# Re-timing the DRAM staging of the attention mask and relative-position tables around the first head pair

A Trainium2 kernel in Tile, reviewed for correctness before it was run.

## The reference

~~~python
import jax, jax.numpy as jnp
from jax import lax
import numpy as np
D_MODEL = 1024
BATCH = 1
SEQ = 1024
DEPTH = 1
GRID_W = 64
CTX_LEN = 256
D_BRANCH = D_MODEL // 2
NA_HEAD_DIM = 64
NA_HEADS = D_BRANCH // NA_HEAD_DIM
WIN_ROWS = 8
WIN_COLS = 16
Q_COLS = 16
BAND_COLS = min(Q_COLS + WIN_COLS, GRID_W)
SHORT_CONV_W = 3
CONF_CONV_W = 31
N_BRANCH = 3
EPS = 1e-6
NEG_INF = -1e30
A_Q = 0 * D_BRANCH
A_K = 1 * D_BRANCH
A_V = 2 * D_BRANCH
A_Z = 3 * D_BRANCH
B_B = 4 * D_BRANCH
B_C = 5 * D_BRANCH
B_V = 6 * D_BRANCH
B_Z = 7 * D_BRANCH
C_GLU = 8 * D_BRANCH
C_Z = 10 * D_BRANCH
GATES = 11 * D_BRANCH
D_IN = GATES + N_BRANCH * D_MODEL
kernel_name = 'hybrid_na_shortconv_conformer_dit'
def rms_norm(x, g):
    x32 = x.astype(jnp.float32)
    y = x32 * lax.rsqrt(jnp.mean(x32 * x32, axis=-1, keepdims=True) + EPS)
    return (y * g.astype(jnp.float32)).astype(x.dtype)
def layer_norm(x, g, b):
    x32 = x.astype(jnp.float32)
    mu = jnp.mean(x32, axis=-1, keepdims=True)
    var = jnp.mean(jnp.square(x32 - mu), axis=-1, keepdims=True)
    y = (x32 - mu) * lax.rsqrt(var + EPS) * g.astype(jnp.float32) + b.astype(jnp.float32)
    return y.astype(x.dtype)
def dw_conv(x, w):
    k = w.shape[0]
    return lax.conv_general_dilated(
        x, w[:, None, :].astype(x.dtype), window_strides=(1,),
        padding=[((k - 1) // 2, k // 2)],
        dimension_numbers=('NWC', 'WIO', 'NWC'),
        feature_group_count=x.shape[-1])
def modulate(x, cond, norm_g, w_ada, b_ada):
    shift, scale, gate = jnp.split(jax.nn.silu(cond) @ w_ada + b_ada, 3, axis=-1)
    if cond.ndim == 2:
        shift, scale, gate = shift[:, None], scale[:, None], gate[:, None]
    return rms_norm(x, norm_g) * (1 + scale) + shift, gate
def heads(t):
    return t.reshape(t.shape[:-1] + (NA_HEADS, NA_HEAD_DIM))
def na_query(z, qn_g):
    return rms_norm(heads(z[..., A_Q:A_K]), qn_g) * NA_HEAD_DIM ** -0.5
def na_kv(zkv, kn_g):
    return rms_norm(heads(zkv[..., :D_BRANCH]), kn_g), heads(zkv[..., D_BRANCH:])
def neighbourhood_attention(q, k, v, kc, vc, rpb):
    bsz, seq, n_h, hd = q.shape
    rows = seq // GRID_W
    win_r = min(WIN_ROWS, rows)
    n_cb = GRID_W // Q_COLS
    qg = q.reshape(bsz, rows, n_cb, Q_COLS, n_h, hd)
    kg = k.reshape(bsz, rows, GRID_W, n_h, hd)
    vg = v.reshape(bsz, rows, GRID_W, n_h, hd)
    qcol = jnp.arange(GRID_W).reshape(n_cb, Q_COLS)
    col_start = jnp.clip(qcol - WIN_COLS // 2, 0, GRID_W - WIN_COLS)
    band_start = jnp.clip(jnp.arange(n_cb) * Q_COLS - WIN_COLS // 2, 0, GRID_W - BAND_COLS)
    band_cols = band_start[:, None] + jnp.arange(BAND_COLS)
    rel = band_cols[:, None, :] - col_start[:, :, None]
    col_valid = (rel >= 0) & (rel < WIN_COLS)
    dcol = jnp.clip(band_cols[:, None, :] - qcol[:, :, None], -(WIN_COLS - 1), WIN_COLS - 1) + WIN_COLS - 1
    n_loc = win_r * BAND_COLS
    def row_block(r):
        rs = jnp.clip(r - win_r // 2, 0, rows - win_r)
        q_r = lax.dynamic_index_in_dim(qg, r, axis=1, keepdims=False)
        k_r = lax.dynamic_slice_in_dim(kg, rs, win_r, axis=1)
        v_r = lax.dynamic_slice_in_dim(vg, rs, win_r, axis=1)
        kb = k_r[:, :, band_cols]
        vb = v_r[:, :, band_cols]
        s_loc = jnp.einsum('bcqhd,brcmhd->bhcqrm', q_r, kb).astype(jnp.float32)
        drow = rs + jnp.arange(win_r) - r + WIN_ROWS - 1
        bias = jnp.transpose(rpb[:, drow][:, :, dcol], (0, 2, 3, 1, 4))
        s_loc = jnp.where(col_valid[:, :, None, :], s_loc + bias.astype(jnp.float32), NEG_INF)
        s_ctx = jnp.einsum('bcqhd,blhd->bhcql', q_r, kc).astype(jnp.float32)
        s = jnp.concatenate([s_loc.reshape(bsz, n_h, n_cb, Q_COLS, n_loc), s_ctx], axis=-1)
        p = jax.nn.softmax(s, axis=-1).astype(v.dtype)
        p_loc = p[..., :n_loc].reshape(bsz, n_h, n_cb, Q_COLS, win_r, BAND_COLS)
        p_ctx = p[..., n_loc:]
        return (jnp.einsum('bhcqrm,brcmhd->bcqhd', p_loc, vb)
                + jnp.einsum('bhcql,blhd->bcqhd', p_ctx, vc))
    out = lax.map(row_block, jnp.arange(rows))
    return jnp.moveaxis(out, 0, 1).reshape(bsz, seq, n_h * hd)
def context_attention(qc, kc, vc):
    s = jnp.einsum('blhd,bmhd->bhlm', qc, kc).astype(jnp.float32)
    p = jax.nn.softmax(s, axis=-1).astype(vc.dtype)
    o = jnp.einsum('bhlm,bmhd->blhd', p, vc)
    return o.reshape(o.shape[:2] + (NA_HEADS * NA_HEAD_DIM,))
def short_conv_branch(z, w_conv):
    bg, cg, val, gz = z[..., B_B:B_C], z[..., B_C:B_V], z[..., B_V:B_Z], z[..., B_Z:C_GLU]
    return bg * dw_conv(cg * val, w_conv) * jax.nn.silu(gz)
def conformer_branch(z, w_conv, b_conv, ln_g, ln_b):
    a, g = z[..., C_GLU:C_GLU + D_BRANCH], z[..., C_GLU + D_BRANCH:C_Z]
    u = dw_conv(a * jax.nn.sigmoid(g), w_conv) + b_conv
    u = jax.nn.silu(layer_norm(u, ln_g, ln_b))
    return u * jax.nn.silu(z[..., C_Z:GATES])
def merge_branches(z, ya, yb, yc, w_out_a, w_out_b, w_out_c, w_o):
    ga, gb, gc = jnp.split(jax.nn.sigmoid(z[..., GATES:]), N_BRANCH, axis=-1)
    m = ga * (ya @ w_out_a) + gb * (yb @ w_out_b) + gc * (yc @ w_out_c)
    return m @ w_o
def hybrid_layer(x, xc, c, c_ctx, lp, update_ctx):
    h, gate = modulate(x, c, lp['norm_g'], lp['w_ada'], lp['b_ada'])
    hc, gate_c = modulate(xc, c_ctx, lp['norm_g'], lp['w_ada'], lp['b_ada'])
    z = h @ lp['w_in']
    if update_ctx:
        zc = hc @ lp['w_in']
        kc, vc = na_kv(zc[..., A_K:A_Z], lp['k_norm_g'])
    else:
        kc, vc = na_kv(hc @ lp['w_in'][:, A_K:A_Z], lp['k_norm_g'])
    q = na_query(z, lp['q_norm_g'])
    k, v = na_kv(z[..., A_K:A_Z], lp['k_norm_g'])
    ya = neighbourhood_attention(q, k, v, kc, vc, lp['rpb']) * jax.nn.silu(z[..., A_Z:B_B])
    yb = short_conv_branch(z, lp['conv_short_w'])
    yc = conformer_branch(z, lp['conv_conf_w'], lp['conv_conf_b'], lp['ln_conf_g'], lp['ln_conf_b'])
    x = x + gate * merge_branches(z, ya, yb, yc, lp['w_out_a'], lp['w_out_b'], lp['w_out_c'], lp['w_o'])
    if update_ctx:
        qc = na_query(zc, lp['q_norm_g'])
        yac = context_attention(qc, kc, vc) * jax.nn.silu(zc[..., A_Z:B_B])
        ybc = short_conv_branch(zc, lp['conv_short_w'])
        ycc = conformer_branch(zc, lp['conv_conf_w'], lp['conv_conf_b'], lp['ln_conf_g'], lp['ln_conf_b'])
        xc = xc + gate_c * merge_branches(zc, yac, ybc, ycc, lp['w_out_a'], lp['w_out_b'], lp['w_out_c'], lp['w_o'])
    return x, xc
def setup_inputs(seed: int = 0) -> dict:
    key = jax.random.key(seed)
    ks = jax.random.split(key, 20)
    def nrm(k, shape, scale):
        return jax.random.normal(k, shape, jnp.float32) * scale
    return {
        'x': nrm(ks[0], (BATCH, SEQ, D_MODEL), 1.0),
        'c': nrm(ks[1], (BATCH, D_MODEL), 1.0),
        'ctx': nrm(ks[2], (BATCH, CTX_LEN, D_MODEL), 1.0),
        'c_ctx': nrm(ks[3], (D_MODEL,), 1.0),
        'norm_g': 1.0 + nrm(ks[4], (DEPTH, D_MODEL), 0.05),
        'w_ada': nrm(ks[5], (DEPTH, D_MODEL, 3 * D_MODEL), D_MODEL ** -0.5),
        'b_ada': nrm(ks[6], (DEPTH, 3 * D_MODEL), 0.02),
        'w_in': nrm(ks[7], (DEPTH, D_MODEL, D_IN), D_MODEL ** -0.5),
        'q_norm_g': 1.0 + nrm(ks[8], (DEPTH, NA_HEAD_DIM), 0.05),
        'k_norm_g': 1.0 + nrm(ks[9], (DEPTH, NA_HEAD_DIM), 0.05),
        'rpb': nrm(ks[10], (DEPTH, NA_HEADS, 2 * WIN_ROWS - 1, 2 * WIN_COLS - 1), 0.1),
        'conv_short_w': nrm(ks[11], (DEPTH, SHORT_CONV_W, D_BRANCH), SHORT_CONV_W ** -0.5),
        'conv_conf_w': nrm(ks[12], (DEPTH, CONF_CONV_W, D_BRANCH), CONF_CONV_W ** -0.5),
        'conv_conf_b': nrm(ks[13], (DEPTH, D_BRANCH), 0.02),
        'ln_conf_g': 1.0 + nrm(ks[14], (DEPTH, D_BRANCH), 0.05),
        'ln_conf_b': nrm(ks[15], (DEPTH, D_BRANCH), 0.02),
        'w_out_a': nrm(ks[16], (DEPTH, D_BRANCH, D_MODEL), D_BRANCH ** -0.5),
        'w_out_b': nrm(ks[17], (DEPTH, D_BRANCH, D_MODEL), D_BRANCH ** -0.5),
        'w_out_c': nrm(ks[18], (DEPTH, D_BRANCH, D_MODEL), D_BRANCH ** -0.5),
        'w_o': nrm(ks[19], (DEPTH, D_MODEL, D_MODEL), D_MODEL ** -0.5),
    }
def reference(x, c, ctx, c_ctx, norm_g, w_ada, b_ada, w_in, q_norm_g, k_norm_g, rpb,
              conv_short_w, conv_conf_w, conv_conf_b, ln_conf_g, ln_conf_b,
              w_out_a, w_out_b, w_out_c, w_o):
    xc = ctx
    for l in range(DEPTH):
        lp = {
            'norm_g': norm_g[l], 'w_ada': w_ada[l], 'b_ada': b_ada[l], 'w_in': w_in[l],
            'q_norm_g': q_norm_g[l], 'k_norm_g': k_norm_g[l], 'rpb': rpb[l],
            'conv_short_w': conv_short_w[l], 'conv_conf_w': conv_conf_w[l],
            'conv_conf_b': conv_conf_b[l], 'ln_conf_g': ln_conf_g[l], 'ln_conf_b': ln_conf_b[l],
            'w_out_a': w_out_a[l], 'w_out_b': w_out_b[l], 'w_out_c': w_out_c[l], 'w_o': w_o[l],
        }
        x, xc = hybrid_layer(x, xc, c, c_ctx, lp, update_ctx=(l < DEPTH - 1))
    return x
_drawn_inputs = setup_inputs
def setup_inputs(seed=0):
    import zlib
    import numpy as np
    out = dict(_drawn_inputs(seed))
    spreads = {}
    factors = {'ctx': 3.369,
     'q_norm_g': 8.0,
     'k_norm_g': 8.0,
     'rpb': 49.503,
     'conv_conf_b': 8.0,
     'ln_conf_g': 7.172,
     'ln_conf_b': 27.228}
    for name, (base, spread) in spreads.items():
        noise = np.random.default_rng([zlib.crc32(name.encode()), seed]).standard_normal(out[name].shape)
        drawn = base * np.exp(spread * noise) if base else spread * noise
        out[name] = __import__('jax').numpy.asarray(drawn.astype(out[name].dtype))
    for name, factor in factors.items():
        out[name] = (out[name] * factor).astype(out[name].dtype)
    return out
~~~

## The kernel before

This version passed the check below.

Parts that the change does not touch are left out, as marked.

~~~python
from contextlib import ExitStack
import concourse.bass as bass
import concourse.tile as tile
from concourse import mybir
from concourse._compat import with_exitstack
from concourse.masks import make_identity
F32 = mybir.dt.float32
F32R = mybir.dt.float32r
BF16 = mybir.dt.bfloat16
AF = mybir.ActivationFunctionType
ALU = mybir.AluOpType
AX = mybir.AxisListType
PSUM = bass.MemoryType.PSUM
DRAM = bass.MemoryType.DRAM
P = 128
D = 1024
KT = 8
S = 1024
L = 256
EPS = 1e-6
HD = 64
IMG_W = 48
TYPE_OFF = (0, 288, 672)
MASK_N = 960
QB = 8
SPAN = 384
KINDS = ((TYPE_OFF[1], 3, 0, 0), (TYPE_OFF[0], 2, 0, SPAN), (TYPE_OFF[2] + 96, 2, 8, SPAN + 256))
FIRST_COL = (0, 8, 0)
BIAS_AT = (SPAN, 0, SPAN + 256)
SLOTS = 20
WARM = 10
NT = 2
ROWS = 15
LAG = 3
EARLY = 6
RAW1 = 6
CTX_AT = (8, 3, 3, 3)
CTX_ROWS = {5: 4, 4: 5, 3: 6, 2: 7, 1: 7, 0: 7}
@with_exitstack
def tile_hybrid(ctx: ExitStack, tc, x, xT, cx, cond, crow, ng, w_ada, b_ada, wqkv, wz,
# ... lines 41 to 43 left out
    cst = ctx.enter_context(tc.tile_pool(name="cst", bufs=1))
    hp_pool = ctx.enter_context(tc.tile_pool(name="hT", bufs=1, reuse_waits="tile"))
    edge = ctx.enter_context(tc.tile_pool(name="edge", bufs=1, side="right"))
    edge.tile([P, 32], F32, name="edge")
    rp = ctx.enter_context(tc.tile_pool(name="rp", bufs=6, side="right"))
    wctx = ExitStack()
    wp = wctx.enter_context(tc.tile_pool(name="w", bufs=9, side="right"))
    dram = ctx.enter_context(tc.tile_pool(name="dram", bufs=1, space=DRAM))
    mctx = ExitStack()
    ps_m = mctx.enter_context(tc.tile_pool(name="ps_m", bufs=2, space=PSUM))
    ps_q = mctx.enter_context(tc.tile_pool(name="ps_q", bufs=1, space=PSUM))
    small = cst.tile([P, 56], F32, name="pad0")
    ident = cst.tile([P, P], F32, name="ident")
    make_identity(nc, ident)
    ones = cst.tile([P, P], F32, name="ones")
    pool.memset(ones, 1.0)
    half_neg = cst.tile([P, 8], F32, name="half_neg")
    pool.memset(half_neg, -0.5)
    def const(src, shape, name):
        t = cst.tile(shape, F32, name=name)
        nc.sync.dma_start(t, src)
        return t
    def rsqrt_mean(dst, ss, n, k):
        pool.tensor_scalar(out=dst, in0=ss, scalar1=1.0 / n, scalar2=EPS, op0=ALU.mult, op1=ALU.add)
        state["pow"] = pool.tensor_tensor(out=dst, in0=dst, in1=half_neg[:, :k], op=ALU.pow)
    def split_chunk(src, n, lo_eng, raw=None):
        wp = state["wp"]
        if raw is None:
            raw = wp.tile([P, 384], F32, tag="wr", name="wr", bufs=3)
            nc.sync.dma_start(raw[:, :n], src)
        hi = wp.tile([P, 384], F32R, tag="wh", name="wh")
        act.copy(hi[:, :n], raw[:, :n])
        lo = wp.tile([P, 384], F32R, tag="wl", name="wl")
# ... lines 77 to 94 left out
    vd = [dram.tile([S, P], F32, name=f"vd{i}") for i in range(4)]
    yad = [dram.tile([P, S], F32, name=f"yad{i}") for i in range(4)]
    ud = [dram.tile([P, S], F32, name=f"ud{i}") for i in range(4)]
    zad = [dram.tile([P, S], F32, name=f"zad{i}") for i in range(4)]
    zbd = [dram.tile([P, S], F32, name=f"zbd{i}") for i in range(4)]
    ysd = [[dram.tile([P, S], F32, name=f"ysd{i}{h}") for h in range(2)] for i in range(4)]
    zcd = [dram.tile([P, S], F32, name=f"zcd{i}") for i in range(4)]
    cvd = [dram.tile([P, S], F32, name=f"cvd{i}") for i in range(4)]
    gd = [dram.tile([P, S], F32, name=f"gd{i}") for i in range(3 * KT)]
    td = [[dram.tile([P, 512], F32, name=f"td{i}{j}") for j in range(4)] for i in range(4)]
    ZA, BG, CG, BV, BZ, CA, CGL, CZ, GT = 0, 4, 8, 12, 16, 20, 24, 28, 32
    B512 = [slice(0, 512), slice(512, 1024)]
    state = {"wp": wp}
    qg8 = cst.tile([P, 1], F32, name="qg8")
    kgn = cst.tile([P, 1], F32, name="kgn")
    def qkv(hp, w=None, cts=None, first=(), psc=None, mid=None):
        w = w or qkv_weights(hp)
        qT = a1.tile([P, QB, P], F32, tag="qT", name="qT")
        kT = a1.tile([P, 8, P], F32, tag="kT", name="kT")
        kcT = a1.tile([P, L], F32, tag="kcT", name="kcT")
        tms = []
        def image(ts):
            for t in ts:
                sl = slice(t * P, (t + 1) * P)
                if t < len(first):
                    ps = first[t]
                else:
                    ps = ps_m.tile([P, 512], F32, tag="m", name="ps")
                    mm3(ps[:, :384], [(hcols(0, k, sl), hcols(1, k, sl), w[k][0], w[k][1]) for k in range(KT)])
                tm = a1.tile([P, 256], F32, tag="tm", name="tm", bufs=5)
                raw = a1.tile([P, 384], F32, tag="raw", name="raw", bufs=3)
                act.copy(raw, ps[:, :384])
                norm(raw[:, :256], tm, 4)
                nc.scalar.dma_start(vd[hp][sl, :], raw[:, 256:])
                tms.append(tm)
                if t % 4 == 3:
                    hf = t // 4
                    ps = ps_q.tile([P, 512], F32, tag="q", name="psq")
                    v = ps.rearrange("p (j r c) -> p r j c", j=8, r=8, c=8)
                    for i in range(4):
                        pe.transpose(out=v[:, 2 * i : 2 * i + 2], in_=tms[i][:, :P], identity=ident)
                    act.activation(qT[:, :, hf * HD : hf * HD + HD], ps.rearrange("p (j n) -> p j n", j=8), AF.Identity, scale=qg8)
                    ps = ps_q.tile([P, 512], F32, tag="q", name="psk")
                    v = ps.rearrange("p (j r c) -> p r j c", j=8, r=8, c=8)
                    for i in range(4):
                        pe.transpose(out=v[:, 2 * i : 2 * i + 2], in_=tms[i][:, P:], identity=ident)
                    act.activation(kT[:, :, hf * HD : hf * HD + HD], ps.rearrange("p (j n) -> p j n", j=8), AF.Identity, scale=kgn)
                    tms.clear()
        def values():
            vb = a1.tile([P, 8, P], F32, tag="vb", name="vb")
            vsrc = vd[hp].rearrange("(r j c) d -> j r c d", r=16, j=8, c=8)
            for j in range(8):
                nc.sync.dma_start(vb[:, j, :], vsrc[j])
            return vb
        def context():
            if not state["vc"]:
                a1.tile([P, 2 * L], F32R, tag="cht", name="cht", bufs=4)
            state["vc"] = 1
            vc = [a1.tile([P, 2, P], F32R, tag=f"vc{h}", name="vc") for h in range(2)]
            pc = psc or [ps_m.tile([P, 512], F32, tag="m", name="psc"), ps_q.tile([P, 512], F32, tag="q", name="psc")]
            for k in range(KT):
                if cts:
                    cht = cts[k // 2][:, k % 2]
                else:
                    cht = a1.tile([P, 2 * L], F32R, tag="cht", name="cht", bufs=4)
                    nc.sync.dma_start(cht.bitcast(F32), chd[k])
                wh, wl = w[k][0][:, 128:384], w[k][1][:, 128:384]
                for t in range(2):
                    o = pc[t][:, :256]
                    a, b = cht[:, t * P : t * P + P], cht[:, L + t * P : L + t * P + P]
                    pe.matmul(o, a, wh, start=k == 0, stop=False)
                    pe.matmul(o, a, wl, start=False, stop=False)
                    pe.matmul(o, b, wh, start=False, stop=k == KT - 1)
            pst_ = ps_q.tile([P, 512], F32, tag="q", name="pskc")
            raws = []
            for t in range(2):
                tm = a1.tile([P, 256], F32, tag="tm", name="tmc", bufs=5)
                raw = a1.tile([P, 384], F32, tag="raw", name="rawc", bufs=3)
                act.copy(raw[:, :256], pc[t][:, :256])
                norm(raw[:, :P], tm[:, :P], 2)
                pe.transpose(out=pst_[:, t * P : (t + 1) * P], in_=tm[:, :P], identity=ident)
                raws.append(raw)
            state["kc"] = state["pow"], state["red"], state["sq"]
            act.activation(kcT, pst_[:, :L], AF.Identity, scale=kgn)
            for t, raw in enumerate(raws):
                for h in range(2):
                    hs = slice(h * HD, h * HD + HD)
                    hi, lo = vc[h][:, t, hs], vc[h][:, t, HD - h * HD : P - h * HD]
                    src = raw[:, P + h * HD : P + h * HD + HD]
                    act.copy(hi, src)
                    with tc.issue_after(state["kc"][0].ins):
                        pool.tensor_tensor(out=lo, in0=src, in1=hi.bitcast(F32), op=ALU.subtract)
            return vc
        if mid:
            image(range(8))
            mid()
            vc = context()
        else:
            image(range(CTX_AT[hp]))
            vc = context()
            image(range(CTX_AT[hp], 8))
        vb = values()
        state[hp] = (qT, kT, kcT, vb, vc)
    def norm(ps, dst, n):
        sq = a1.tile([P, 256], F32, tag="sqh", name="sqh", bufs=1)
        state["sq"] = act.activation(sq[:, : n * HD], ps, AF.Square)
        ss = cst.tile([P, 4], F32, tag="ssh", name="ssh", bufs=3)
        state["red"] = dve.tensor_reduce(out=ss[:, :n], in_=sq[:, : n * HD].rearrange("p (h d) -> p h d", d=HD), axis=AX.X, op=ALU.add)
        rsqrt_mean(ss[:, :n], ss[:, :n], HD, n)
        dve.tensor_tensor(out=dst.rearrange("p (h d) -> p h d", d=HD), in0=ps.rearrange("p (h d) -> p h d", d=HD),
                          in1=ss[:, :n].rearrange("p (h o) -> p h o", o=1).broadcast_to([P, n, HD]), op=ALU.mult)
    hlf = [[hp_pool.tile([P, 2, 512], F32R, name=f"ha{k}") for k in range(KT)]]
    def hcols(part, k, sl):
        o = sl.start // 512
        return hlf[o][k][:, part, sl.start - o * 512 : sl.stop - o * 512]
    chd = dram.tile([KT, P, 2 * L], F32, name="chd")
    def tmp(name="tmp"):
        return rp.tile([P, 512], F32, tag="tmp", name=name)
    mkd = dram.tile([P, 672], F32, name="mkd")
    rpd = dram.tile([8, P, 12, IMG_W], F32, name="rpd")
    def eight_columns():
        for hf in range(2):
            hs = slice(hf * HD, hf * HD + HD)
            o = 0
            for src, j, c0, _ in KINDS:
                at_ = mkd[hs, o : o + j * 96].rearrange("(r c) n -> r c n", c=8)
                nc.sync.dma_start(at_, mask[hf].rearrange("(r c) n -> r c n", c=16)[:, c0 : c0 + 8, src : src + j * 96])
                o += j * 96
            for head in range(8):
                to = rpd[head, hs].rearrange("(r c) k m -> r c (k m)", c=8)
                k0 = (4 - 4 * hf) * IMG_W
                nc.sync.dma_start(to, rpbs[head].rearrange("(r c) k m -> r c (k m)", c=16)[:, :8, k0 : k0 + 12 * IMG_W])
    a1ctx = ExitStack()
    a1 = a1ctx.enter_context(tc.tile_pool(name="a1", bufs=1))
    A_t = cst.tile([P, KT, 2], F32, name="A_t")
    state["vc"] = 0
    B_t = cst.tile([P, KT, 2], F32, name="B_t")
    def glu(i, load=None):
        for _ in glu_steps(i, load):
            pass
    def glu_steps(i, load=None):
        sg = []
        load = load or (lambda src: load_w(src, KT, pool))
        w = load(wz[CGL + i])
        for b in range(2):
            ps = ps_m.tile([P, 512], F32, tag="m", name="gps")
            mm3(ps, [(w[k][0], w[k][1], hcols(0, k, B512[b]), hcols(1, k, B512[b])) for k in range(KT)])
            t = tmp("flt")
            act.activation(t, ps, AF.Sigmoid)
            sg.append(t)
        yield
        w = load(wz[CA + i])
        for b in range(2):
            ps = ps_m.tile([P, 512], F32, tag="m", name="aps")
            mm3(ps, [(w[k][0], w[k][1], hcols(0, k, B512[b]), hcols(1, k, B512[b])) for k in range(KT)])
            dve.tensor_tensor(out=sg[b], in0=ps, in1=sg[b], op=ALU.mult)
            nc.sync.dma_start(ud[i][:, B512[b]], sg[b])
    with tc.tile_pool(name="st", bufs=1) as st, tc.tile_pool(name="ps_t", bufs=1, space=PSUM) as pst:
        zr = rp.tile([P, 512], F32R, tag="tmp", name="zr")
        dve.tensor_copy(zr, half_neg[:, 0:1].broadcast_to([P, 512]))
        warm = pst.tile([P, 512], F32, tag="t", name="warm", bufs=NT)
        for i in range(WARM):
            pe.matmul(warm, zr[:, :P], zr, start=True, stop=True)
        def row4k(name, dt=F32):
            return st.tile([P, D], dt, tag="row", name=name, bufs=ROWS)
        def four(t):
# ... lines 261 to 264 left out
        sig = cst.tile([P, KT, 2], F32, name="sig")
        act.activation(sig, cond_t, AF.Sigmoid)
        dve.tensor_tensor(out=cond_t, in0=cond_t, in1=sig, op=ALU.mult)
        def silu_rows(i):
            r = st.tile([P, D], F32, name=("sc", "sc1")[i])
            for h in range(2):
                ps = pst.tile([P, 512], F32, tag="t", name="c_ps", bufs=NT)
# ... lines 272 to 278 left out
        def load_w_ada(k):
            ws = []
            for j in (1, 0):
                w = four(hp_pool.tile([P, D], F32, tag=f"hb{7 - 2 * k - j}", name="wada") if 2 * k + j < EARLY else row4k("wada"))
# ... lines 283 to 288 left out
        def normed(xt, eng=dve):
            sq = st.tile([P, 2, 2, 256], BF16, tag="sq", name="sq")
            n = state["x"] = state.get("x", -1) + 1
            ss, rs = small[:, n : n + 1], small[:, 10 + n : 11 + n]
            act.activation(sq, xt, AF.Square, accum_out=ss)
# ... lines 294 to 299 left out
        def modulated(k, tiles, i, hi, lo, on=act, sub=dve):
            n = len(tiles) * P
            pt = pst.tile([P, 512], F32, tag="t", name="xT_ps", bufs=NT)
# ... lines 303 to 306 left out
            xh = st.tile([P, 512], F32, tag="xh", name="xh", bufs=3)
# ... lines 308 to 315 left out
        b1 = cst.tile([P, KT], F32, name="b1")
        pool.tensor_scalar(out=b1, in0=b_t[:, 8:16], scalar1=1.0, scalar2=None, op0=ALU.add)
        x0 = [load_x(x, t, four(a1.tile([P, D], F32, tag=("qT", "kT", "vb")[t], name="xt")) if t < 3 else four(row4k("xt"))) for t in range(4)]
        wa = [load_w_ada(0)]
        scx = silu_rows(1)
        first = [ps_m.tile([P, 512], F32, tag="m", name="ps") for t in range(2)]
        first += [pst.tile([P, 512], F32, tag="k", name="ps", bufs=3) for t in range(3)]
        first.append(ps_q.tile([P, 512], F32, tag="q", name="ps"))
        dx = small[:, 36:52].rearrange("p (k j) -> p k j", j=2)
        w0 = []
        def image_ada(k):
            junk = st.tile([P, 2, 2, 256], BF16, tag="junk", name="junk", bufs=1)
# ... lines 328 to 331 left out
            dve.tensor_scalar(out=A_t[:, k, 0:1], in0=da[:, 0:1], scalar1=b1[:, k : k + 1], scalar2=ng_t[:, k : k + 1], op0=ALU.add, op1=ALU.mult)
            state["ada"] = dve.tensor_scalar(out=B_t[:, k, 0:1], in0=da[:, 1:2], scalar1=b_t[:, k : k + 1], scalar2=None, op0=ALU.add)
        def ctx_ada(i):
            k, j = i // 2, i % 2
            junk = st.tile([P, 2, 2, 256], BF16, tag="junk", name="junk", bufs=1)
# ... lines 337 to 348 left out
        def second(k):
            hlf[1].append(hp_pool.tile([P, 2, 512], F32R, tag=f"hb{k}", name=f"hb{k}"))
            modulated(k, x1, 0, hcols(0, k, slice(512, 768)), hcols(1, k, slice(512, 768)))
            outer(k, (4, 5))
        for k in range(KT):
# ... lines 354 to 358 left out
            w0.append([wp.tile([P, 384], F32R, tag=t, name=t) for t in ("wh", "wl")])
            act.copy(w0[k][0], raw)
            with tc.issue_after(state["ada"].ins):
                dve.tensor_tensor(out=w0[k][1], in0=raw, in1=w0[k][0].bitcast(F32), op=ALU.subtract)
            modulated(k, x0, 0, hcols(0, k, B512[0]), hcols(1, k, B512[0]))
            outer(k, range(4))
            with tc.issue_after(state["ada"].ins):
                for i in CTX_ROWS:
                    if CTX_ROWS[i] == k:
# ... lines 368 to 372 left out
            if k == KT - 1:
                x2 = [normed(load_x(x, t, four(row4k("xt"))), act) for t in (6, 7)]
        for k in range(KT - LAG, KT):
            second(k)
        late = [i ^ 1 for i in range(2 * KT) if i ^ 1 not in CTX_ROWS]
        qg_t = const(qg, [P, 1], "qg_t")
        kg_t = const(kg, [P, 1], "kg_t")
        dve.tensor_scalar(out=qg8, in0=qg_t, scalar1=HD ** -0.5, scalar2=None, op0=ALU.mult)
        dve.tensor_scalar(out=kgn, in0=kg_t, scalar1=-1.0, scalar2=None, op0=ALU.mult)
        def rest_image():
            for k in range(KT):
                modulated(k, x2, 0, hcols(0, k, slice(768, S)), hcols(1, k, slice(768, S)), (act, dve)[k % 2])
                with tc.issue_after(state["ada"].ins):
                    for i in late[: 1 + k % 2]:
                        ctx_ada(late.pop(0))
        rest_image()
        xc = [normed(load_x(cx, t, four(row4k("xt"))), (dve, act)[t]) for t in range(2)]
        pool.tensor_tensor(out=A_t[:, :, 1], in0=dx[:, :, 0], in1=b1, op=ALU.add)
        pool.tensor_tensor(out=A_t[:, :, 1], in0=A_t[:, :, 1], in1=ng_t, op=ALU.mult)
        pool.tensor_tensor(out=B_t[:, :, 1], in0=dx[:, :, 1], in1=b_t[:, :8], op=ALU.add)
        ch0 = []
        def load_rows(src):
            hi, lo = row4k("ghi", F32R), row4k("glo", F32R)
            for o in range(0, D, 384):
                sl = slice(o, min(o + 384, D))
                raw = wp.tile([P, 384], F32, tag="wr", name="wr", bufs=3)
                n = sl.stop - o
                nc.sync.dma_start(raw[:, :n], src[:, sl])
                act.copy(hi[:, sl], raw[:, :n])
                dve.tensor_tensor(out=lo[:, sl], in0=raw[:, :n], in1=hi[:, sl].bitcast(F32), op=ALU.subtract)
            return [(hi[:, k * P : k * P + P], lo[:, k * P : k * P + P]) for k in range(KT)]
        def context_h():
            for k in range(0, KT, 2):
                c = two(row4k("ch0", F32R))
                for i in range(2):
                    modulated(k + i, xc, 1, c[:, i, :L], c[:, i, L:], dve, pool)
                nc.sync.dma_start(chd[k : k + 2].rearrange("k p n -> p k n"), c.bitcast(F32))
                ch0.append(c)
        def middle():
            g = glu_steps(0, load_rows)
            for c in (0, 1, 0):
                context_h() if c else next(g, None)
        eight_columns()
        w1raw = []
        for k in range(0, RAW1, 2):
            r = row4k("w1raw")
            nc.sync.dma_start(r[:, :768], wqkv[1, :, k * 384 : k * 384 + 768])
            w1raw += [r[:, :384], r[:, 384:768]]
        qkv(0, w0, ch0, first, [pst.tile([P, 512], F32, tag="k", name="psc", bufs=3) for _ in range(2)], middle)
        w1 = [split_chunk(wqkv[1, :, k * 384 : k * 384 + 384], 384, (dve, pool)[k % 2], w1raw[k] if k < RAW1 else None)
              for k in range(KT)]
    with tc.tile_pool(name="at", bufs=1, reuse_waits="tile") as at, \
            tc.tile_pool(name="ps_s", bufs=1, space=PSUM) as ps_s, \
            tc.tile_pool(name="ps_p", bufs=2, space=PSUM) as ps_p:
        mk = at.tile([P, 768], BF16, name="mk")
        for o, n in ((0, 288), (288, 384)):
            mt_ = tmp("mt_")
            nc.sync.dma_start(mt_[:, :n], mkd[:, o : o + n])
            act.copy(mk[:, o : o + n], mt_[:, :n])
        biases = []
        for h in range(2):
            t = at.tile([P, SPAN + 512], F32, name=f"bias{h}")
            pool.memset(t, 1e30)
            biases.append(t)
        qlz = []
        for h in range(2):
            t = at.tile([P, QB, P], F32R, name=f"qlz{h}")
            pool.memset(t[HD - h * HD : P - h * HD].bitcast(F32), 0.0)
            qlz.append(t)
        phl = [at.tile([P, SLOTS, P], F32R, name=n) for n in ("phi", "plo")]
        def stacks(hp, h):
            qT, kT, kcT, vb, vc = state[hp]
            hs = slice(h * HD, h * HD + HD)
            os = slice(HD - h * HD, P - h * HD)
            qd = at.tile([P, QB, P], F32R, tag=f"qd{h}", name="qd")
            ql = qlz[h]
            ks = at.tile([P, 8, P], F32R, tag=f"ks{h}", name="ks")
            kc = at.tile([P, L], F32R, tag=f"kc{h}", name="kc")
            vs = at.tile([P, 8, P], F32R, tag=f"vs{h}", name="vs")
            dve.tensor_copy(qd[hs], qT[hs])
            dve.tensor_copy(qd[os], qT[hs])
            dve.tensor_tensor(out=ql[hs], in0=qT[hs], in1=qd[hs].bitcast(F32), op=ALU.subtract)
            act.copy(kc[hs], kcT[hs])
            dve.tensor_tensor(out=kc[os], in0=kcT[hs], in1=kc[hs].bitcast(F32), op=ALU.subtract)
            act.copy(ks[hs], kT[hs])
            dve.tensor_tensor(out=ks[os], in0=kT[hs], in1=ks[hs].bitcast(F32), op=ALU.subtract)
            act.copy(vs[:, :, hs], vb[:, :, hs])
            pool.tensor_tensor(out=vs[:, :, os], in0=vb[:, :, hs], in1=vs[:, :, hs].bitcast(F32), op=ALU.subtract)
            return qd, ql, ks, kc, vs, vc[h]
        def bias_of(head):
            t = biases[head % 2]
            for r0 in (0, 6):
                img = at.tile([P, 8, IMG_W], F32, tag="img", name="img", bufs=1)
                nc.sync.dma_start(img[:, :6], rpd[head, :, r0 : r0 + 6])
                for hf in range(2):
                    hs = slice(hf * HD, hf * HD + HD)
                    o = 0
                    for (_, j, _, to), m in zip(KINDS, FIRST_COL):
                        dst = t[hs, to : to + j * P].rearrange("p (j r c) -> p j r c", j=j, r=16)[:, :, 4 * hf + r0 : 4 * hf + r0 + 6]
                        mv = mk[hs, o : o + j * 96].rearrange("p (j r c) -> p j r c", j=j, r=12)[:, :, r0 : r0 + 6]
                        iv = img[hs, :6, m : m + 8 * j].rearrange("p r (j c) -> p j r c", j=j)
                        pool.tensor_tensor(out=dst, in0=mv, in1=iv, op=ALU.subtract)
                        o += j * 96
# ... lines 476 to 478 left out
        def scores(b0, qd, ql, ks, kc, bias):
            sc = ps_s.tile([P, 2, L], F32, tag="sc", name="sc")
            mn = cst.tile([P, 8], F32, tag="mn", name="mn", bufs=4)
# ... lines 482 to 486 left out
            for i in range(2):
# ... lines 488 to 491 left out
                sl = ps_s.tile([P, 512], F32, tag="sl", name="sl")
                pe.matmul(sl[:, :n], qd[:, b], ks[:, j0:j1], start=True, stop=False)
                pe.matmul(sl[:, :n], ql[:, b], ks[:, j0:j1], start=False, stop=True)
                pt = at.tile([P, SPAN + L], F32, tag="pt", name="pt", bufs=4)
# ... lines 496 to 505 left out
        def turned(srcs, hi, lo, dims):
            pp = ps_p.tile([P, 512], F32, tag="pp", name="pp")
# ... lines 508 to 512 left out
        def attend(hp):
            ya = at.tile([P, 16, 64], F32, tag="ya", name="ya", bufs=1)
            for h in range(2):
                bias = bias_of(2 * hp + h)
                qd, ql, ks, kc, vs, vc = stacks(hp, h)
                hs = slice(h * HD, h * HD + HD)
                os = slice(HD - h * HD, P - h * HD)
                for half in range(2):
                    q0, k0 = 4 * half, 3 * half
                    py = ps_s.tile([P, 512], F32, tag="py", name="py")
                    sent = []
                    def weigh(w, s0, s1, o, last=False):
                        for part in phl:
                            state["py"] = pe.matmul(py[:, o * P : (o + s1 - s0) * P], w, part[:, s0:s1].rearrange("p s n -> p (s n)"),
                                                    start=not sent, stop=last and part is phl[1], skip_group_check=True)
                            sent.append(1)
# ... lines 529 to 544 left out
                        upto = k0 + 5 if b0 > q0 else b0 + 1
                        while done < upto:
                            keys(done)
                            done += 1
                    for t in range(2):
                        weigh(vc[:, t, :], 12 + 4 * t, 16 + 4 * t, 0, t == 1)
                    to = ya[hs, :, 32 * half : 32 * half + 32].rearrange("p r (b c) -> p b r c", b=4)
                    yv = py.rearrange("p (b r c) -> p b r c", b=4, r=16)
                    act.copy(to, yv[os])
                    state["ya"] = dve.tensor_tensor(out=to, in0=yv[hs], in1=to, op=ALU.add)
            nc.sync.dma_start(yad[hp], ya.rearrange("p r c -> p (r c)"))
        def plain(ct, dst, gate=False):
            w = load_w(wz[ct], KT, pool)
            for b in range(2):
                ps = ps_m.tile([P, 512], F32, tag="m", name="zaps")
                mm3(ps, [(w[k][0], w[k][1], hcols(0, k, B512[b]), hcols(1, k, B512[b])) for k in range(KT)])
                t = tmp("flt")
                act.activation(t, ps, AF.Sigmoid)
                if not gate:
                    dve.tensor_tensor(out=t, in0=ps, in1=t, op=ALU.mult)
                nc.sync.dma_start(dst[:, B512[b]], t)
        def h_sums(j):
            def whole(o, k):
                t = tmp("hsum")
                pool.tensor_tensor(out=t, in0=hlf[o][k][:, 0].bitcast(F32), in1=hlf[o][k][:, 1].bitcast(F32), op=ALU.add)
                return t
            def less(i, a, b):
                pool.tensor_tensor(out=b, in0=a, in1=b, op=ALU.subtract)
                nc.sync.dma_start(td[i][j], b)
            t1, b12 = whole(0, j), whole(1, j)
            less(0, b12, t1)
            b22 = whole(1, 4 + j)
            less(2, b22, b12)
            less(1, b22, t1)
            b21 = whole(0, 4 + j)
            less(3, b21, t1)
        with tc.issue_after(state["kc"][0].ins), tc.issue_after(state["kc"][1].ins), tc.issue_after(state["kc"][2].ins):
            attend(0)
        for hp in range(4):
            if hp:
                attend(hp)
            if hp < 3:
                qkv(hp + 1, w1 if hp == 0 else None)
            if hp < 3:
                for j in ((), (0,), (1,))[hp]:
                    h_sums(j)
                glu(hp + 1)
        for j in (2, 3):
            h_sums(j)
        for i in range(4):
            plain(ZA + i, zad[i])
        for i in range(4):
            plain(BZ + i, zbd[i])
    a1ctx.close()
    tp = ctx.enter_context(tc.tile_pool(name="tp", bufs=1, reuse_waits="tile"))
    sctx = ExitStack()
    sp = sctx.enter_context(tc.tile_pool(name="sp", bufs=1, reuse_waits="tile"))
    cf_t = const(cf, [P, 4, 31], "cf_t")
    cfb_t = const(cfb, [P, 4], "cfb_t")
    cs_t = const(cs, [P, 4, 3], "cs_t")
    def s512(name, tag="s", bufs=5, dt=F32):
        return sp.tile([P, 512], dt, tag=tag, name=name, bufs=bufs)
    def split(hi, lo, src, eng):
        act.copy(hi, src)
        eng.tensor_tensor(out=lo, in0=src, in1=hi.bitcast(F32), op=ALU.subtract)
    def sub(eng, dst, a, b):
        eng.tensor_tensor(out=dst, in0=a, in1=b, op=ALU.subtract)
    def pair(t):
        return t[:, 0], t[:, 1]
    B11 = [pair(hlf[0][j]) for j in range(4)]
    B21 = [pair(hlf[0][4 + j]) for j in range(4)]
    B22 = [pair(hlf[1][4 + j]) for j in range(4)]
    T = [[pair(tp.tile([P, 2, 512], F32R, tag=f"T{i}", name=f"T{i}", bufs=4)) for j in range(4)] for i in (1, 2, 3)]
# ... lines 618 to 623 left out
    for i in (1, 0, 2):
        load_t(T[i], i)
    with tc.issue_after(state["py"].ins):
        for i in (6, 7):
            plain(GT + 2 * KT + i, gd[2 * KT + i], True)
# ... lines 629 to 631 left out
    wq = ctx.enter_context(tc.tile_pool(name="wq", bufs=1, side="right", reuse_waits="tile"))
    pctx = gctx
    ps_g = gctx.enter_context(tc.tile_pool(name="ps_g", bufs=6, space=PSUM, reuse_waits="tile"))
    ps_c = gctx.enter_context(tc.tile_pool(name="ps_c", bufs=1, space=PSUM, reuse_waits="tile"))
    def bank(name):
        return ps_g.tile([P, 512], F32, tag="g", name=name)
    def conv_steps():
        for i in range(4):
            u = sp.tile([P, 1056], F32, tag="upad", name="upad", bufs=2)
# ... lines 641 to 643 left out
            acc = [ps_c.tile([P, 512], F32, tag=f"cv{b}", name="cv") for b in range(2)]
# ... lines 645 to 660 left out
    def wsplit(src, eng):
        hi = wq.tile([P, 512], F32R, tag="wh", name="wh", bufs=8)
        lo = wq.tile([P, 512], F32R, tag="wl", name="wl", bufs=8)
# ... lines 664 to 677 left out
    def ev(name):
        return sp.tile([P, 512], F32, tag="ev", name=name, bufs=4)
    def group(ct0, ct1, use0, use1, few=pool, early=False):
        raw = []
        for ct in (ct0, ct1):
            if early:
                r = sp.tile([P, S], F32, tag="y", name="wry", bufs=2)
            else:
                r = wq.tile([P, D], F32, tag="wr", name="wr", bufs=3)
# ... lines 687 to 723 left out
    def of(kind, name, dt=F32R):
        tag = homes[kind][turn[kind] % len(homes[kind])]
        turn[kind] += 1
        if tag[0] == "T":
            return tp.tile([P, S], dt, tag=tag, name=name, bufs=4)
        return hp_pool.tile([P, S], dt, tag=tag, name=name)
# ... lines 730 to 749 left out
    def w_raw(br, dm):
        r = wq.tile([P, D], F32, tag="wr", name="wro", bufs=3)
# ... lines 752 to 765 left out
    def last_two(cts, uses):
        raw, sums = [], []
        for n, (ct0, ct1) in enumerate(cts):
            r = []
            for ct in (ct0, ct1):
                t = sp.tile([P, S], F32, tag="y", name="wry", bufs=2) if n else wq.tile([P, D], F32, tag="wr", name="wr", bufs=3)
# ... lines 772 to 849 left out
    def spill_split(t, i, b, eng):
        hi, lo = (s512(nm, "hs", 4, F32R) for nm in ("ysh", "ysl"))
        split(hi, lo, t, eng)
        for h, o in enumerate((hi, lo)):
            nc.sync.dma_start(ysd[i][h][:, B512[b]], o.bitcast(F32))
    def b_start(i):
        u = sp.tile([P, 1026], F32, tag="bu", name="bu", bufs=1)
# ... lines 857 to 869 left out
    def b_end(i, u):
        y = sp.tile([P, S], F32, tag="y", name="by", bufs=2)
# ... lines 872 to 901 left out
    bp = ctx.enter_context(tc.tile_pool(name="bp", bufs=1, reuse_waits="tile"))
    ps_x = ctx.enter_context(tc.tile_pool(name="ps_x", bufs=6, space=PSUM, reuse_waits="tile"))
    ps_l = ctx.enter_context(tc.tile_pool(name="ps_l", bufs=2, space=PSUM, reuse_waits="tile"))
    def big(name, n=S, dt=F32):
        return bp.tile([P, n], dt, tag="big", name=name, bufs=8)
    lng_t = const(lng, [P, 4], "lng_t")
    lnb_t = const(lnb, [P, 4], "lnb_t")
    cst.tile([P, 16], F32, name="pad1")
    onesr = cst.tile([P, P], F32R, name="onesr")
    cst.tile([P, 112], F32, name="pad2")
# ... lines 912 to 923 left out
    def merge(br, ys, beside=lambda dm, b: None):
        for dm in range(KT):
# ... lines 926 to 929 left out
            for b in range(2):
                sl = B512[b]
                ps = ps_x.tile([P, 512], F32, tag="x", name="ops")
# ... lines 933 to 949 left out
    gate = cst.tile([P, KT], F32, name="gate")
    def ltmp(name):
        return bp.tile([P, 512], F32, tag="ltmp", name=name, bufs=2)
    def col_sums(src_fn, res):
        for b in range(2):
            ps = ps_l.tile([P, 512], F32, tag="l", name="sums")
# ... lines 956 to 959 left out
            for i in range(4):
                s = src_fn(i, b)
                hi = bp.tile([P, 512], F32R, tag="lnh", name="lnh", bufs=3)
                lo = bp.tile([P, 512], F32R, tag="lnl", name="lnl", bufs=3)
# ... lines 964 to 974 left out
    def norm_steps():
# ... lines 976 to 983 left out
        var = cst.tile([P, KT], F32, name="var")
# ... lines 985 to 1004 left out
        for b in range(2):
            ps = ps_l.tile([P, 512], F32, tag="l", name="rstd")
# ... lines 1007 to 1063 left out
    def m_sums(j):
        with tc.issue_after(state["fin"].ins):
# ... lines 1066 to 1074 left out
            for blocks, tag, r in ((M22, j, b22), (MT4, 4 + j, raw[2])):
                blocks[j] = halves(hp_pool.tile([P, S], F32R, tag=f"ha{tag}", name="mb"))
                split(*blocks[j], r, dve)
    def fin_bank(name):
        return ps_x.tile([P, 512], F32, tag="x", name=name)
    def w_sum(name, a, b, op):
        state["ws"] = state.get("ws", 0) + 1
        t = bp.tile([P, 512], F32, tag=("lnh", "lnl")[state["ws"] % 2], name=name, bufs=3)
        pool.tensor_tensor(out=t, in0=a, in1=b, op=op)
        return t
    def w_rows(n):
        out_ = []
        for i in range(2):
            r = wq.tile([P, D], F32, tag="wr", name="wrf", bufs=3)
# ... lines 1089 to 1096 left out
    def fin_first(n):
# ... lines 1098 to 1100 left out
        p1, v = held[n] = halves(big("pv"))
        state["fin"] = act.copy(p1, a)
        s1 = w_sum("s1", a21, a22, ALU.add)
        w12 = wsplit(a12, pool)
# ... lines 1105 to 1147 left out
def _mask():
    import numpy as np
    m = np.zeros((2, P, MASK_N), np.float32)
    for hf in range(2):
        for ty, cb in enumerate((0, 1, 3)):
            j0, j1 = max(0, 2 * cb - 1), min(8, 2 * cb + 3)
            r = np.arange(8)[:, None] + 8 * hf
            kr = np.arange(12)[None, :] + 4 * hf
            rs = np.clip(r - 4, 0, 8)
            okr = (kr >= rs) & (kr < rs + 8)
# ... lines 1158 to 1162 left out
            n = (j1 - j0) * 96
            m[hf, :, TYPE_OFF[ty] : TYPE_OFF[ty] + n] = np.where(ok, 0.0, 1e30).reshape(P, n)
    return m
def arrays(i):
# ... lines 1167 to 1174 left out
    return {
# ... lines 1176 to 1188 left out
        "qg": c(np.tile(a["q_norm_g"][0], 2).reshape(P, 1)),
        "kg": c(np.tile(a["k_norm_g"][0], 2).reshape(P, 1)),
# ... lines 1191 to 1198 left out
def build(ins):
    import concourse.bacc as bacc
    nc = bacc.Bacc("TRN2", target_bir_lowering=False, num_devices=1, dynamic_dma_scratch_size=1024)
    aps = {n: nc.dram_tensor(f"in_{n}", v.shape, F32, kind="ExternalInput").ap() for n, v in ins.items()}
    out = nc.dram_tensor("out_0", (KT, P, S), F32, kind="ExternalOutput").ap()
    with tile.TileContext(nc, schedule_with_timeline_sim=True) as tc:
        tile_hybrid(tc, **aps, out=out)
    return nc
def kernel(**inputs):
    from concourse.bass_utils import run_bass_kernel_spmd
    import numpy as np
    ins = arrays(inputs)
    nc = build(ins)
    r = run_bass_kernel_spmd(nc, [{f"in_{n}": v for n, v in ins.items()}], core_ids=[0])
    return np.ascontiguousarray(r.results[0]["out_0"].reshape(D, S).T).reshape(1, S, D)
~~~

## The change

The single up-front helper that repacked the mask and all eight heads' bias tables into DRAM scratch is split into `mask_columns` and `table_columns(heads)`. The mask and the tables of heads 0 and 1 are to be issued on the SP queue behind the context-half stores in `middle`. The tables of heads 2 to 7 are to follow the value loads of the first head pair. The aim is to keep these many-descriptor copies out of the way of the weight and activation loads that gate the first projections, using `issue_after` edges on recorded DMA instructions.

~~~diff
--- before.py
+++ after.py
@@ -143,9 +143,9 @@
         def values():
             vb = a1.tile([P, 8, P], F32, tag="vb", name="vb")
             vsrc = vd[hp].rearrange("(r j c) d -> j r c d", r=16, j=8, c=8)
             for j in range(8):
-                nc.sync.dma_start(vb[:, j, :], vsrc[j])
+                state["vb"] = nc.sync.dma_start(vb[:, j, :], vsrc[j])
             return vb
         def context():
             if not state["vc"]:
                 a1.tile([P, 2 * L], F32R, tag="cht", name="cht", bufs=4)
@@ -211,18 +211,20 @@
     def tmp(name="tmp"):
         return rp.tile([P, 512], F32, tag="tmp", name=name)
     mkd = dram.tile([P, 672], F32, name="mkd")
     rpd = dram.tile([8, P, 12, IMG_W], F32, name="rpd")
-    def eight_columns():
+    def mask_columns():
         for hf in range(2):
             hs = slice(hf * HD, hf * HD + HD)
             o = 0
             for src, j, c0, _ in KINDS:
                 at_ = mkd[hs, o : o + j * 96].rearrange("(r c) n -> r c n", c=8)
                 nc.sync.dma_start(at_, mask[hf].rearrange("(r c) n -> r c n", c=16)[:, c0 : c0 + 8, src : src + j * 96])
                 o += j * 96
-            for head in range(8):
-                to = rpd[head, hs].rearrange("(r c) k m -> r c (k m)", c=8)
+    def table_columns(heads):
+        for head in heads:
+            for hf in range(2):
+                to = rpd[head, hf * HD : hf * HD + HD].rearrange("(r c) k m -> r c (k m)", c=8)
                 k0 = (4 - 4 * hf) * IMG_W
                 nc.sync.dma_start(to, rpbs[head].rearrange("(r c) k m -> r c (k m)", c=16)[:, :8, k0 : k0 + 12 * IMG_W])
     a1ctx = ExitStack()
     a1 = a1ctx.enter_context(tc.tile_pool(name="a1", bufs=1))
@@ -405,15 +407,18 @@
             for k in range(0, KT, 2):
                 c = two(row4k("ch0", F32R))
                 for i in range(2):
                     modulated(k + i, xc, 1, c[:, i, :L], c[:, i, L:], dve, pool)
-                nc.sync.dma_start(chd[k : k + 2].rearrange("k p n -> p k n"), c.bitcast(F32))
+                state["chd"] = nc.sync.dma_start(chd[k : k + 2].rearrange("k p n -> p k n"), c.bitcast(F32))
                 ch0.append(c)
         def middle():
             g = glu_steps(0, load_rows)
             for c in (0, 1, 0):
                 context_h() if c else next(g, None)
-        eight_columns()
+            if c:
+                with tc.issue_after(state["chd"].ins):
+                    mask_columns()
+                    table_columns((0, 1))
         w1raw = []
         for k in range(0, RAW1, 2):
             r = row4k("w1raw")
             nc.sync.dma_start(r[:, :768], wqkv[1, :, k * 384 : k * 384 + 768])
@@ -577,8 +582,10 @@
             less(2, b22, b12)
             less(1, b22, t1)
             b21 = whole(0, 4 + j)
             less(3, b21, t1)
+        with tc.issue_after(state["vb"].ins):
+            table_columns(range(2, 8))
         with tc.issue_after(state["kc"][0].ins), tc.issue_after(state["kc"][1].ins), tc.issue_after(state["kc"][2].ins):
             attend(0)
         for hp in range(4):
             if hp:
~~~

## The check

The check is the build for the chip, then a run in the instruction-level simulator with its race detector on. The run must end, and the outputs must be finite and agree with the reference within bounds. The ways it can end:

A. it passes
B. a data race: two accesses to the same memory (SBUF, PSUM or DRAM) that nothing orders, a PSUM bank conflict among them
C. a semaphore race: a wait that different increments can meet, or an increment or clear that is not ordered with a wait and can change what the wait sees
D. deadlock or hang: instructions wait on each other for ever, whether the build finds the cycle, the simulator stops, or the run times out
E. NaN or inf turns up in an output or on the way
F. wrong values: finite, but they differ from the reference by more than the check allows
G. a read of memory that was never written or still holds another tile's data, or an access out of bounds
H. the build refuses the kernel: no space, an operand or instruction that the hardware rules do not allow, or a check of the builder such as low-precision accumulation
I. the chip stops the program with an error

## The review, before the run

The change moves DRAM-to-DRAM copies and adds ordering edges. No SBUF tile, PSUM bank or arithmetic changes, so the risk lies in whether each staged region is still written, and before its reader.

**Readers.** `mkd` is `[P, 672]`. At the start of the attention block it is read in two pieces, `mkd[:, o : o + n]` for (0, 288) and (288, 384), which cover all 672 columns. `rpd` is read in `bias_of` by `rpd[head, :, r0 : r0 + 6]`. `attend(0)` uses heads 0 and 1, and later pairs use heads 2 to 7.

**Writers before.** `eight_columns()` ran unconditionally. It wrote 3*96 + 2*96 + 2*96 = 672 columns of `mkd` for both partition halves, and all eight heads of `rpd`.

**Writers after, heads 2 to 7.** `table_columns(range(2, 8))` is called unconditionally before `attend(0)`. `state["vb"]` has been set by then, because `qkv(0, ...)` ends with `values()`. The edge points from the last `vb` load to later SP copies, and those loads do not depend on the tables, so there is no cycle. The swapped loop order names the same slices: `hf * HD : hf * HD + HD` equals the old `hs`, and `k0` is unchanged.

**Writers after, mask and heads 0 and 1.** This is the place that deserves the least trust. The only calls sit in `middle`, under `if c:`. That line is indented like `for c in (0, 1, 0):`, not like the loop's body. It therefore runs once, after the loop ends.

Trip by trip, c = 0 advances the GLU generator, c = 1 runs `context_h()`, and c = 0 advances the generator again. After the loop `c` is 0, so the test is false. `middle` is called once, through `mid()` in `qkv(0, ...)`. Neither `mask_columns()` nor `table_columns((0, 1))` is ever emitted. Had the block been inside the loop, it would have run on the second trip, just after `state["chd"]` was set.

No other line writes `mkd`, and no other call covers heads 0 and 1 of `rpd`. The whole of `mkd` and two of the eight head slabs of `rpd` have no writer. The omitted-line markers fall elsewhere, and the removed call was the only caller of the old helper.

**Consequence.** The first load of `mkd` into `mt_` reads DRAM that nothing wrote. With NaN fill, `act.copy(mk[:, o : o + n], mt_[:, :n])` makes both copied pieces of `mk` NaN. `pool.tensor_tensor(out=dst, in0=mv, in1=iv, op=ALU.subtract)` then spoils the bias of every head, because `mk` is shared. Heads 0 and 1 also load `img` from unwritten slabs of `rpd`. If the run continued, NaN would pass through the scores into `yad` and the output. The first event is the read of unwritten scratch, whether the tool objects at the tile without a writer or at the bytes. The doubt is whether the report names the unwritten read or the NaN.

**Checked and found safe.**
- `state["chd"]` and `state["vb"]` hold the results of `dma_start` calls whose destinations and sources are unchanged.
- `chd` is still written by `context_h` before later head pairs read it; the first pair uses `ch0` directly.
- `biases` and `qlz` are still filled by `memset`, and their use is unchanged.
- Tile orders the written slabs of `rpd` against their reads by dependency; `issue_after` only adds an edge on the issuing queue.
- The `rp` slots used by `mt_` and the DRAM allocation sizes are unchanged, so space is not at risk.
- No new engine touches PSUM and no manual semaphore appears.

Chances: A 3%, B 1%, C 1%, D 2%, E 20%, F 2%, G 66%, H 4%, I 1%.

Forecast: G

## The result

The version produced NaN or inf.

~~~text
NonfiniteError: mkd_176 has 36864 nan elements, 100%
~~~

## The repair

A later version passed the same check. Against the failing version:

~~~diff
--- before.py
+++ after.py
@@ -408,22 +408,21 @@
                 c = two(row4k("ch0", F32R))
                 for i in range(2):
                     modulated(k + i, xc, 1, c[:, i, :L], c[:, i, L:], dve, pool)
                 state["chd"] = nc.sync.dma_start(chd[k : k + 2].rearrange("k p n -> p k n"), c.bitcast(F32))
                 ch0.append(c)
         def middle():
             g = glu_steps(0, load_rows)
             for c in (0, 1, 0):
                 context_h() if c else next(g, None)
-            if c:
-                with tc.issue_after(state["chd"].ins):
-                    mask_columns()
-                    table_columns((0, 1))
+            with tc.issue_after(state["chd"].ins):
+                mask_columns()
+                table_columns((0, 1))
         w1raw = []
         for k in range(0, RAW1, 2):
             r = row4k("w1raw")
             nc.sync.dma_start(r[:, :768], wqkv[1, :, k * 384 : k * 384 + 768])
             w1raw += [r[:, :384], r[:, 384:768]]
         qkv(0, w0, ch0, first, [pst.tile([P, 512], F32, tag="k", name="psc", bufs=3) for _ in range(2)], middle)
         w1 = [split_chunk(wqkv[1, :, k * 384 : k * 384 + 384], 384, (dve, pool)[k % 2], w1raw[k] if k < RAW1 else None)
               for k in range(KT)]
     with tc.tile_pool(name="at", bufs=1, reuse_waits="tile") as at, \
~~~

## Why

The fault is the placement of `if c:` in `middle`. It is indented like `for c in (0, 1, 0):`, so it runs once, after the loop. The last value of `c` is then 0, the test is false, and neither `mask_columns()` nor `table_columns((0, 1))` is traced.

`middle` is called once, as `mid()` inside `qkv(0, ...)`, and no other caller of `mask_columns` is shown. The change also removed `eight_columns()`, which had written these regions unconditionally. So the DRAM tile `mkd` is left with no writer, and so are the slabs of `rpd` for heads 0 and 1. Heads 2 to 7 still get theirs from `table_columns(range(2, 8))`.

The order of events follows from the first consumer. At the start of the attention block the loop over `((0, 288), (288, 384))` issues `nc.sync.dma_start(mt_[:, :n], mkd[:, o : o + n])`. The simulator fills unwritten memory with NaN, so the source of that copy is all NaN.

The count in the message fits this load exactly. The first piece has 128 partitions of 288 columns, and 128 × 288 = 36864. The second piece would have 128 × 384 = 49152 elements, and the whole tile 128 × 672 = 86016. The check therefore fired on the source slice of the first piece, with 100% of it NaN. It fired before the data could reach `act.copy(mk[:, o : o + n], mt_[:, :n])` or any score.

Had the run gone on, `mk` would have been NaN in both pieces. `bias_of` subtracts `img` from `mk` for every head, so all heads would have been spoiled (not run). The unwritten `rpd` slabs would have put NaN into `img` for heads 0 and 1 as well (not run).

The repair deletes `if c:` and dedents its body. The two calls are now traced once, after the loop over `(0, 1, 0)`. All 672 columns of `mkd` are written, since 3 × 96 + 2 × 96 + 2 × 96 = 672, on both partition halves. The slabs of heads 0 and 1 are written too.

This is a cure: the missing data is produced, and the passing run includes the comparison with the reference. Nothing in it relaxes a check.

The line `with tc.issue_after(state["chd"].ins):` is kept unchanged and played no part in the failure. It only adds an ordering edge to instructions traced inside the block, and in the failing version there were none. `state["vb"]`, `state["chd"]` and the split of the helper into two are also unrelated, because they stay in the version that passes.

Two things are not settled. The run stopped at `mkd`, so the unwritten `rpd` slabs are shown by the code and not by a message. No run tests the `if c:` block moved into the loop body, where it would run on the second trip (not run).

## On a chip

Yes, the fault would do harm on a chip: the loads of `mkd` and of the `rpd` slabs for heads 0 and 1 would take whatever that scratch DRAM happened to hold, and the values of `mkd` would enter the attention bias of every head through `mk`, those of the slabs the bias of heads 0 and 1 through `img`. This rests on the code; nothing shown says what unwritten scratch DRAM contains, so whether the output would be NaN or finite but wrong is open.

## The review in hindsight

The review named the cause, but it chose G and the result was E.

The deciding step was the trip count: "After the loop `c` is 0, so the test is false." From there it found `mkd` and two slabs of `rpd` without a writer, and it named the first load into `mt_` as the first reader. The message confirms that load by its tensor name and its count together; the count alone would also fit a load of `rpd[head, :, r0 : r0 + 6]`, since 128 × 6 × 48 = 36864.

The flaw is in the last step, from cause to symptom: "The first event is the read of unwritten scratch, whether the tool objects at the tile without a writer or at the bytes." That assumed a read without a writer is reported as such. Yet the review had already written "With NaN fill", and a DRAM tile that no instruction ever writes has no race partner and no earlier owner shown. Here the checker reported the NaN values in the operand of the first DMA, which is a report of non-finite data. The review did state the doubt and gave E 20%.

Its path of NaN through the scores to the output, which it gave only for the case that the run continued, describes a later stage than the one reached, since the run ended at the DMA's source.

## What to carry to other kernels

When a change splits or moves a helper that fills scratch memory, list every region it used to write and find the line that writes each one now, with the guard on that line evaluated. A condition on a loop variable placed after the loop sees only the last value, so work it out from the loop's tuple. In this simulator a DRAM tile that was never written can surface as a non-finite operand at its first load, and matching both the tensor's name and the element count to a slice helps to find which load it was.
